# Forward pass of a Fourier, S5, attention and RWKV layer stack

A Trainium2 kernel in raw Bass, and a series of changes to it. Each change is traced through the code, then its result is given.

Instructions are recorded into one `Queue` per engine and played back in order; each recorded `op` increments its queue's semaphore by 1, and later work waits on (semaphore, count) tokens. The ACT, DVE and Pool queues are serial, so each `op` there also waits for that queue's previous count, while SP issues the DMAs, whose `Lane` semaphores rise by 16 per transfer. The operands of `gemm` are split into high and low float32r parts, PSUM is handed out as two rings of four banks with a `free` token each, and weight units are loaded into raw buffers ahead of use. `s5_prep` builds the S5 tables in the background during the first layer, and `s5`, `attention` and `mixers` take tiles from `ExitStack` blocks whose bytes are reused. `fence` makes the four compute engines wait on one another's counts, and on any DMA tokens it is given, before such a reuse.

## The inputs

The reference program's inputs, by name, type and shape:

~~~text
x: float32 [1, 512, 1024]
norm_mix_g: float32 [4, 1024]
norm_ffn_g: float32 [4, 1024]
fnet_w_out: float32 [2, 1024, 1024]
s5_lambda_re: float32 [1, 2, 64, 64]
s5_lambda_im: float32 [1, 2, 64, 64]
s5_log_dt: float32 [1, 2, 64]
s5_b_re: float32 [1, 2, 64, 64, 16]
s5_b_im: float32 [1, 2, 64, 64, 16]
s5_c_re: float32 [1, 2, 64, 16, 64]
s5_c_im: float32 [1, 2, 64, 16, 64]
s5_d: float32 [1, 1024]
s5_w_glu: float32 [1, 1024, 2048]
attn_w_qkv: float32 [1, 1024, 9216]
attn_q_gain: float32 [1, 3, 64]
attn_k_gain: float32 [1, 3, 64]
attn_w_o: float32 [1, 1024, 1024]
rel_bias: float32 [32, 48]
ffn_w_gate_up: float32 [4, 1024, 5632]
ffn_w_down: float32 [4, 2816, 1024]
norm_g_2: float32 [1, 1024]
w_in_2: float32 [1, 1024, 3652]
b_forget_2: float32 [1, 4]
rwkv_mu_2: float32 [1, 832]
rwkv_w0_2: float32 [1, 256]
rwkv_w2_2: float32 [1, 32, 256]
rwkv_a0_2: float32 [1, 256]
rwkv_a2_2: float32 [1, 32, 256]
rwkv_k_k_2: float32 [1, 256]
rwkv_k_a_2: float32 [1, 256]
rwkv_r_k_2: float32 [1, 4, 64]
rwkv_ln_g_2: float32 [1, 256]
rwkv_ln_b_2: float32 [1, 256]
lru_conv_w_2: float32 [1, 4, 256]
lru_conv_b_2: float32 [1, 256]
lru_w_a_2: float32 [1, 4, 64, 64]
lru_b_a_2: float32 [1, 256]
lru_w_x_2: float32 [1, 4, 64, 64]
lru_b_x_2: float32 [1, 256]
lru_lambda_2: float32 [1, 256]
w_out_2: float32 [1, 1024, 1024]
final_g_2: float32 [1024]
~~~

## The kernel

This version passes the check below. Parts that the changes do not touch are left out, as marked.

~~~python
from contextlib import ExitStack
import numpy as np
import concourse.bass as bass
from concourse import mybir
F32 = mybir.dt.float32
R32 = mybir.dt.float32r
ALU = mybir.AluOpType
ACT = mybir.ActivationFunctionType
AX = mybir.AxisListType.X
RAWS = 2
SLOTS = 3
UT = 16
class Queue:
    def __init__(self, sem, serial=False):
        self.sem, self.n, self.items, self.seen, self.serial = sem, 0, [], {}, serial
    def wait(self, *toks):
        for t in toks:
            if t is None:
                continue
            if isinstance(t, list):
                self.wait(*t)
                continue
            sem, val = t
            if self.seen.get(sem.name, 0) < val:
                self.seen[sem.name] = val
                self.items.append(lambda e, sem=sem, val=val: e.wait_ge(sem, val))
    def op(self, fn, *waits):
        self.wait(*waits)
        if self.serial and self.n:
            self.wait((self.sem, self.n))
        self.n += 1
        self.items.append(lambda e: fn(e).then_inc(self.sem, 1))
        return (self.sem, self.n)
    def raw(self, fn, *waits):
        self.wait(*waits)
        self.items.append(fn)
    def play(self, e):
        for f in self.items:
            f(e)
class Lane:
    def __init__(self, sem):
        self.sem, self.n = sem, 0
    def dma(self, q, out, in_, *waits):
        q.wait(*waits)
        self.n += 16
        q.items.append(lambda e: e.dma_start(out, in_).then_inc(self.sem, 16))
        return (self.sem, self.n)
def tt(q, out, a, b, op, *w):
    return q.op(lambda e: e.tensor_tensor(out, a, b, op), *w)
def ts(q, out, a, s1, s2, op0, op1, *w):
    if op1 is None:
        return q.op(lambda e: e.tensor_scalar(out, a, s1, None, op0), *w)
    return q.op(lambda e: e.tensor_scalar(out, a, s1, s2, op0, op1), *w)
def stt(q, out, a, s, b, op0, op1, *w):
    return q.op(lambda e: e.scalar_tensor_tensor(out=out, in0=a, scalar=s, in1=b, op0=op0, op1=op1), *w)
def cp(q, out, a, *w):
    return q.op(lambda e: e.tensor_copy(out, a), *w)
def red(q, out, a, op, *w):
    return q.op(lambda e: e.tensor_reduce(out, a, AX, op), *w)
def scan(q, out, a, b, init, op0, op1, *w):
    return q.op(lambda e: e.tensor_tensor_scan(out, a, b, init, op0, op1), *w)
def recip(q, out, a, *w):
    return q.op(lambda e: e.reciprocal(out, a), *w)
def mset(q, out, v, *w):
    return q.op(lambda e: e.memset(out, v), *w)
def act(q, out, a, f, *w, scale=1.0, bias=0.0, accum=None):
    if accum is not None:
        return q.op(lambda e: e.activation(out, a, f, bias=bias, scale=scale, accum_out=accum), *w)
    return q.op(lambda e: e.activation(out, a, f, bias=bias, scale=scale), *w)
def mm(q, out, lhsT, rhs, start, stop, *w):
    q.raw(lambda e: e.matmul(out, lhsT, rhs, start=start, stop=stop, skip_group_check=True), *w)
def mmt(q, out, lhsT, rhs, start, stop, *w):
    return q.op(lambda e: e.matmul(out, lhsT, rhs, start=start, stop=stop, skip_group_check=True), *w)
def tr(q, out, in_, ident, *w):
    q.raw(lambda e: e.transpose(out, in_, ident), *w)
def trt(q, out, in_, ident, *w):
    return q.op(lambda e: e.transpose(out, in_, ident), *w)
class Bank:
    def __init__(self, ap):
        self.ap, self.free = ap, None
class Banks:
    def __init__(self, banks):
        self.banks, self.n = banks, 0
    def next(self):
        b = self.banks[self.n % len(self.banks)]
        self.n += 1
        return b
class Core:
    def __init__(self, nc, ctx, dram):
        self.nc, self.ctx, self.dram = nc, ctx, dram
        self.PE, self.AC, self.DV, self.PO, self.SP = (
            Queue(ctx.enter_context(nc.semaphore(f"q_{n}")), n in ("act", "dve", "pool")) for n in ("pe", "act", "dve", "pool", "sp"))
        self.nlanes = 0
        self.ntmp = 0
        pb = [ctx.enter_context(nc.psum_tensor(f"ps{i}", [128, 512], F32)) for i in range(8)]
        self.gb = Banks([Bank(t[:, :]) for t in pb[0:4]])
        self.mb = Banks([Bank(t[:, :]) for t in pb[4:8]])
        self.raw = [self.sb(ctx, f"raw{i}", [128, 2048]) for i in range(RAWS)]
        self.wh = [self.sb(ctx, f"wh{i}", [128, 2048], R32) for i in range(SLOTS)]
        self.wl = [self.sb(ctx, f"wl{i}", [128, 2048], R32) for i in range(SLOTS)]
        self.rawlane = [self.lane() for _ in range(RAWS)]
        self.rawfree = [None] * RAWS
        self.wfree = [None] * SLOTS
        self.wready = [None] * SLOTS
        self.units = []
        self.nstaged = 0
        self.nloaded = 0
        self.loadtok = {}
        self.nsplit = 0
        self.used = 0
        self.bgs = []
        self.ft = []
    def sb(self, ctx, name, shape, dt=F32):
        self.ntmp += 1
        return ctx.enter_context(self.nc.sbuf_tensor(f"{name}_{self.ntmp}", shape, dt))
    def lane(self):
        self.nlanes += 1
        return Lane(self.ctx.enter_context(self.nc.semaphore(f"lane{self.nlanes}")))
    def load(self, upto):
        while self.nloaded < min(upto + 1, len(self.units)):
            i = self.nloaded
            s = i % RAWS
            src, _, ready = self.units[i]
            self.loadtok[i] = self.rawlane[s].dma(self.SP, self.raw[s][:, 0:src.shape[1]], src, self.rawfree[s], ready)
            self.nloaded += 1
# ... lines 126 to 143 left out
    def bg(self):
        for g in list(self.bgs):
            try:
                next(g)
            except StopIteration:
                self.bgs.remove(g)
# ... lines 150 to 160 left out
    def release(self, i, tok):
        t = self.units[i][1]
        if t is False:
            self.rawfree[i % RAWS] = tok
        else:
            self.wfree[t] = tok
    def fence(self, *dmas):
        qs = (self.PE, self.AC, self.DV, self.PO)
        toks = [(q.sem, q.n) for q in qs if q.n] + list(dmas)
        for q in qs:
            q.wait(*toks)
        self.ft = toks
class Tiles:
    def __init__(self, C):
        self.C, self.at, self.u = C, UT, None
# ... lines 176 to 211 left out
def norm(C, S, g, hf=None):
# ... lines 213 to 225 left out
    return a
def add_x(C, S, m, out, p, last=True):
    t = tt(C.DV, S.x[:, m, :], S.x[:, m, :], out.ap, ALU.add, p)
    out.free = t
    if last:
        square_in(C, S, m, t)
    return t
# ... lines 233 to 240 left out
def ffn(C, S, T, g):
    norm(C, S, g)
    NH = 11
    with ExitStack() as st:
        ah = C.sb(st, "ah", [128, NH, 512], R32)
        al = C.sb(st, "al", [128, NH, 512], R32)
        sg = [C.sb(st, f"sg{i}", [128, 512]) for i in range(2)]
        af = sg
        afree = [None, None]
        down = None
        for half in range(2):
            at = []
            for j in range(NH):
                i = j % 2
                bg, bu = C.gb.next(), C.gb.next()
                rhs = lambda k: (S.hh[:, k, :], S.hl[:, k, :], S.ht[k])
                C.PE.wait(bg.free)
                pg = gemm(C, T, bg.ap, rhs, 8)
                C.PE.wait(bu.free)
                pu = gemm(C, T, bu.ap, rhs, 8)
                if half == 1 and j == NH - 1:
                    S.hfree = pu
                a = act(C.AC, sg[i][:, :], bg.ap, ACT.Silu, pg, afree[i])
                bg.free = a
                m = tt(C.DV, af[i][:, :], sg[i][:, :], bu.ap, ALU.mult, a, pu)
                bu.free = m
                c = act(C.AC, ah[:, j, :], af[i][:, :], ACT.Copy, m, down)
                d = tt(C.DV, al[:, j, :], af[i][:, :], ah[:, j, :].bitcast(F32), ALU.subtract, c, down)
                afree[i] = d
                at.append([c, d])
                C.bg()
                C.bg()
            for m in range(8):
                b = C.gb.next()
                C.PE.wait(b.free)
                down = gemm(C, T, b.ap, lambda k: (ah[:, k, :], al[:, k, :], at[k]), NH)
                add_x(C, S, m, b, down, half == 1)
                C.bg()
        C.fence()
# ... lines 280 to 344 left out
TWO_PI_A = 6.28125
TWO_PI_B = 0.0019350051879882812
TWO_PI_C = 3.0199159819567e-07
ROUND = 12582912.0
def cmul(C, q, dr, di, ar, ai, br, bi, t, *w):
    a = tt(q, t[0], ar, br, ALU.mult, *w)
    b = tt(q, t[1], ai, bi, ALU.mult, *w)
    e = tt(q, t[2], ar, bi, ALU.mult, *w)
    f = tt(q, t[3], ai, br, ALU.mult, *w)
    g = tt(q, dr, t[0], t[1], ALU.subtract, a, b)
    return [g, tt(q, di, t[2], t[3], ALU.add, e, f)]
def s5_prep(C, S, st):
    d = C.dram
    D, A, P, PE = C.DV, C.AC, C.PO, C.PE
    lr = C.sb(st, "s5lr", [128, 64]); li = C.sb(st, "s5li", [128, 64]); dt = C.sb(st, "s5dt", [128, 64])
    E = C.sb(st, "s5E", [128, 2, 10, 64])
    G = C.sb(st, "s5G", [128, 2, 8, 64])
# ... lines 362 to 370 left out
    if True:
# ... lines 372 to 379 left out
        ai = tt(D, u[1], li[:, :], dt[:, :], ALU.mult, a)
        mg = act(A, u[2], u[0], ACT.Exp, ar)
        k = ts(D, u[3], u[1], float(1 / (2 * np.pi)), ROUND, ALU.mult, ALU.add, ai)
        k = ts(D, u[3], u[3], ROUND, None, ALU.subtract, None, k)
        k = stt(D, u[1], u[3], -TWO_PI_A, u[1], ALU.mult, ALU.add, k)
        k = stt(D, u[1], u[3], -TWO_PI_B, u[1], ALU.mult, ALU.add, k)
        k = stt(D, u[1], u[3], -TWO_PI_C, u[1], ALU.mult, ALU.add, k)
        k = ts(D, u[1], u[1], 3.1415925, -3.1415925, ALU.min, ALU.max, k)
        sn = act(A, u[4], u[1], ACT.Sin, k)
        s2 = act(A, u[5], u[1], ACT.Sin, k, scale=0.5)
        c = tt(D, u[5], u[5], u[5], ALU.mult, s2)
        c = ts(D, u[5], u[5], -2.0, 1.0, ALU.mult, ALU.add, c)
        p1 = [tt(D, pw[:, 0, 1, :], u[2], u[5], ALU.mult, c, mg), tt(D, pw[:, 1, 1, :], u[2], u[4], ALU.mult, sn)]
        p0 = [mset(D, pw[:, 0, 0, :], 1.0), mset(D, pw[:, 1, 0, :], 0.0)]
        yield
        p = p1
        for i in range(2, 9):
            j = i // 2
            p = cmul(C, D, pw[:, 0, i, :], pw[:, 1, i, :], pw[:, 0, j, :], pw[:, 1, j, :],
                     pw[:, 0, i - j, :], pw[:, 1, i - j, :], u, p)
        yield
        a = tt(D, u[0], lr[:, :], lr[:, :], ALU.mult, p)
        b = tt(D, u[1], li[:, :], li[:, :], ALU.mult, p)
        a = tt(D, u[0], u[0], u[1], ALU.add, a, b)
        a = recip(D, u[0], u[0], a)
        c = ts(D, li[:, :], li[:, :], -1.0, None, ALU.mult, None, b)
        b = [tt(D, lr[:, :], lr[:, :], u[0], ALU.mult, a), tt(D, li[:, :], li[:, :], u[0], ALU.mult, a, c)]
        c = ts(D, u[4], pw[:, 0, 1, :], -1.0, None, ALU.add, None, p)
        f = cmul(C, D, u[5], u[6], u[4], pw[:, 1, 1, :], lr[:, :], li[:, :], u, b, c)
        ends = []
        for i in range(10):
            for hf, s in ((0, i if i < 9 else 0), (1, 9 - i if i else 0)):
                ends.append(cp(P, E[64 * hf:64 * hf + 64, :, i, :], pw[64 * hf:64 * hf + 64, :, s, :], p, p0))
        e8 = [cp(D, S.l8r[:, 0, :], pw[:, 0, 8, :], p), cp(D, S.l8r[:, 1, :], pw[:, 0, 8, :], p),
              ts(D, S.l8i[:, 0, :], pw[:, 1, 8, :], -1.0, None, ALU.mult, None, p), cp(D, S.l8i[:, 1, :], pw[:, 1, 8, :], p)]
        yield
        for i in range(8):
            w = cmul(C, D, pw[:, 0, i, :], pw[:, 1, i, :], pw[:, 0, i, :], pw[:, 1, i, :], u[5], u[6], u, f, ends, e8)
            f = w
        for i in range(8):
            for hf, s in ((0, 7 - i), (1, i)):
                ends.append(cp(P, G[64 * hf:64 * hf + 64, :, i, :], pw[64 * hf:64 * hf + 64, :, s, :], w))
        S.l8t = e8
        yield
    bl = C.lane(); ol = C.lane(); wl = C.lane(); kl = C.lane()
    bfree = [ends[-1], w]
    cefree = wnfree = [ends[-1], w]
    wtfree = tkfree = None
    tfree = [ends[-1], w]
    for pc in range(16):
        b = bl.dma(C.SP, bc[:, :, :, :], d["s5bc"][pc], bfree)
        done = []
        for (tab, ns, cr, ci, out, fr) in ((E, 10, 2, 3, ce, cefree), (G, 8, 0, 1, wn, wnfree)):
            n = 4 * ns * 16
            v = [t.rearrange("p (g s x) -> p g s x", g=4, s=ns) for t in (t1[:, 0:n], t2[:, 0:n])]
            er, ei = (tab[:, r, :, 4 * pc:4 * pc + 4].rearrange("p s (g x) -> p g s x", x=1)
                      .broadcast_to([128, 4, ns, 16]) for r in range(2))
            xr, xi = (bc[:, r, :, :].rearrange("p g (s x) -> p g s x", s=1).broadcast_to([128, 4, ns, 16])
                      for r in (cr, ci))
            o = [out[:, r, :, :, :] for r in range(2)]
# ... lines 440 to 469 left out
        a = act(A, tk[:, :, 7:15, :], va, ACT.Copy, pm, wtfree)
        c = act(A, tk[:, :, 0:7, :], vb[:, :, 0:7, :], ACT.Copy, pm, wtfree)
        e = tt(D, tk[:, :, 7, :], tk[:, :, 7, :], vb[:, :, 7, :], ALU.add, a, c)
        ba.free, bb.free = a, e
        tkfree = kl.dma(C.SP, d["sK"][:, 960 * pc:960 * pc + 960], wt[0:16, :, :, :].rearrange("p g r x -> p (g r x)")[:, 0:960], e)
        yield
        for r in range(2):
            b4 = C.mb.next()
            PE.wait(b4.free)
            for g in range(4):
                pm = trt(PE, b4.ap[:, 128 * g:128 * g + 128], wn[:, r, g, :, :].rearrange("p s x -> p (s x)"), S.ident)
            b4.free = wc = act(A, wt[:, :, r, :], b4.ap.rearrange("p (g x) -> p g x", g=4), ACT.Copy, pm, tkfree)
        wnfree = pm
        cefree = [pm, o]
# ... lines 484 to 487 left out
    for t in range(8):
        dst = d["sT"][:, 16 * t:16 * t + 16, :].rearrange("u q (g x) -> q u g x", g=16)
        for un in range(4):
            tok = tl.dma(C.SP, dst[:, un, :, :], src[:, 16 * un:16 * un + 16, (7 - t) * 16:(7 - t) * 16 + 128], tkfree)
    S.prep = [cefree, wtfree, tok]
    yield
def s5(C, S, T, g):
    D, A, P, PE = C.DV, C.AC, C.PO, C.PE
    d = C.dram
    r = rstd(C, S)
    hl_ = C.lane()
    with ExitStack() as st:
        U = C.sb(st, "U", [128, 64, 64])
        H = C.sb(st, "H", [128, 64, 2, 64])
        hf = [C.sb(st, f"hf{i}", [128, 2, 8, 64]) for i in range(2)]
        dsk = C.sb(st, "dsk", [128, 64])
        s1 = C.sb(st, "s1", [128, 2, 64])
        s2 = C.sb(st, "s2", [128, 2, 64])
        dl = C.lane()
        dk = dl.dma(C.SP, dsk[:, :], d["s5d"], C.ft)
        fr = [None, None]
        lanes = [C.lane(), C.lane()]
        for k in range(8):
            i = k % 2
            v = lambda t: t.rearrange("p (m t) -> p m t", t=8)
            a = stt(D, S.ht_f[i][:, :].rearrange("p (t m) -> p m t", t=8), v(S.x[:, k, :]),
                    S.gains[:, 8 * g + k:8 * g + k + 1], v(S.rs[:, :]), ALU.mult, ALU.mult, r, fr[i], S.htffree[i])
            fr[i] = lanes[i].dma(C.SP, d["hx"][128 * k:128 * k + 128, :], S.ht_f[i][:, :], a)
        S.rsfree = a
        S.htffree = list(fr)
# ... lines 518 to 521 left out
        z = mset(P, H[:, 0, :, :], 0.0)
        vt = [z]
        for un in range(8):
            w, _, ready, idx = C.unit()
# ... lines 526 to 533 left out
            for ri in range(2):
                pv = bs[ri].ap.rearrange("p (g m) -> p m g", g=8)
                o = H[:, 1:64, ri, 8 * un:8 * un + 8]
                if ri == 0:
                    a = act(A, o[0:64], pv[0:64, 0:63, :], ACT.Copy, pm)
                    b = act(A, o[64:128], pv[64:128, 63:0:-1, :], ACT.Copy, pm)
                else:
                    a = cp(D, o[0:64], pv[0:64, 0:63, :], pm)
                    b = cp(D, o[64:128], pv[64:128, 63:0:-1, :], pm)
                bs[ri].free = b
                vt = vt[:1] + [a, b] if ri == 0 else vt + [a, b]
        pend = []
        for un in range(4):
            w, _, ready, idx = C.unit()
            wv = w[:, :].rearrange("p (g x) -> p g x", g=16)
            for h in range(2):
# ... lines 550 to 554 left out
                uv = U[:, 16 * un + 8 * h:16 * un + 8 * h + 8, :]
                ds = dsk[:, 16 * un + 8 * h:16 * un + 8 * h + 8].rearrange("p (g m) -> p g m", m=1).broadcast_to([128, 8, 64])
                a = tt(P, uv, uv, ds, ALU.mult, pm, dk)
                b.free = pm
                pend.append((b, uv, a))
                if len(pend) == 1:
                    pass
                bb, vv, aa = pend.pop(0)
                bb.free = tt(D, vv, vv, bb.ap.rearrange("p (g m) -> p g m", g=8), ALU.add, aa)
            C.release(idx, pm)
            C.load(idx + 2)
        ytok = bb.free
        hs = [(0, 32), (32, 64)]
        last = [vt, vt]
        for s in range(1, 64):
            toks = []
            for n, (a0, a1) in enumerate(hs):
                pr, cu = H[:, s - 1, :, a0:a1], H[:, s, :, a0:a1]
                a = tt(D, s1[:, :, a0:a1], pr, S.l8r[:, :, a0:a1], ALU.mult, last[n], S.l8t)
                b = tt(D, s2[:, :, a0:a1], H[:, s - 1, ::-1, a0:a1], S.l8i[:, :, a0:a1], ALU.mult, last[n])
                toks.append((a, b))
            for n, (a0, a1) in enumerate(hs):
                c = tt(D, s1[:, :, a0:a1], s1[:, :, a0:a1], H[:, s, :, a0:a1], ALU.add, toks[n][0])
                toks[n] = (c, toks[n][1])
            for n, (a0, a1) in enumerate(hs):
                last[n] = tt(D, H[:, s, :, a0:a1], s1[:, :, a0:a1], s2[:, :, a0:a1], ALU.add, *toks[n])
        hfree = [None, None]
        for un in range(8):
            i = un % 2
            w, _, ready, idx = C.unit()
            wv = w[:, :].rearrange("p (g r x) -> p g r x", g=8, r=2)
            hv = hf[i][:, :, :, :].rearrange("p r g m -> p m r g")
            hc = []
            for ri in range(2):
                q = A if ri == 0 else D
                for p0, sl in ((0, slice(0, 64)), (64, slice(63, None, -1))):
                    o, s_ = hf[i][p0:p0 + 64, ri, :, :].rearrange("p g m -> p m g"), H[p0:p0 + 64, sl, ri, 8 * un:8 * un + 8]
                    hc.append(act(A, o, s_, ACT.Copy, last[0], last[1], hfree[i]) if ri == 0 else
                              cp(D, o, s_, last[0], last[1], hfree[i]))
            b = C.gb.next()
            PE.wait(b.free, ready, hc)
            for gg in range(8):
                for ri in range(2):
                    pm = mmt(PE, b.ap[:, 64 * gg:64 * gg + 64], wv[:, gg, ri, :], hf[i][:, ri, gg, :], ri == 0, ri == 1)
            hfree[i] = pm
            C.release(idx, pm)
            C.load(idx + 2)
            uv = U[:, 8 * un:8 * un + 8, :]
            b.free = ytok = tt(D, uv, uv, b.ap.rearrange("p (g m) -> p g m", g=8), ALU.add, pm, ytok)
        yl = C.lane()
        hx = d["yx"].rearrange("(g q) (t m) -> t q g m", q=16, t=8)
        for t in range(8):
            yt = yl.dma(C.SP, hx[t], U[16 * t:16 * t + 16, :, :], ytok)
        C.fence(yt)
    with ExitStack() as st:
        yb = [C.sb(st, f"yb{i}", [128, 512]) for i in range(4)]
        gb = [C.sb(st, f"gb{i}", [128, 512]) for i in range(2)]
        sg = [C.sb(st, f"sgl{i}", [128, 512]) for i in range(2)]
        lanes = [C.lane() for _ in range(4)]
        yf = [None] * 4
        gf = [None] * 2
        S.ht = []
        for k in range(8):
            i = k % 4
            l = lanes[i].dma(C.SP, yb[i][:, :], d["yx"][128 * k:128 * k + 128, :], yt, yf[i])
            a = act(A, gb[k % 2][:, :], yb[i][:, :].rearrange("p (t m) -> p m t", t=8), ACT.Gelu_apprx_tanh, l, gf[k % 2])
            yf[i] = a
            c = act(A, S.hh[:, k, :], gb[k % 2][:, :], ACT.Copy, a, S.hfree)
            gf[k % 2] = tt(D, S.hl[:, k, :], gb[k % 2][:, :], S.hh[:, k, :].bitcast(F32), ALU.subtract, c, S.hfree)
            S.ht.append([c, gf[k % 2]])
# ... lines 625 to 641 left out
BW = [383, 255, 255]
BO = [0, 383, 638]
BN = 896
# ... lines 645 to 664 left out
def toeplitz(C, g, w):
    return bass.AP(C.dram["sB"].tensor, 128 * BO[g] + 127, [[BW[g] - 1, 128], [128 * BN, 16], [1, w]])
def natural(g, ap, b):
    n = (1, 4, 4)[g]
    if n == 1:
        return ap
    return ap.rearrange("p (c i) -> p i c", c=n) if b else ap.rearrange("p (i c) -> p i c", c=n)
def attention(C, S, T, g_):
    D, A, P, PE = C.DV, C.AC, C.PO, C.PE
    d = C.dram
    norm(C, S, g_)
    with ExitStack() as st:
# ... lines 677 to 683 left out
        with ExitStack() as s2:
            V = C.sb(s2, "V", [128, 5, 1024])
            qk = [[C.sb(s2, f"qk{i}{j}", [128, 512]) for j in range(2)] for i in range(2)]
            Pm = [C.sb(s2, f"Pm{i}", [128, 2, 4, 256]) for i in range(2)]
            PT = [C.sb(s2, f"PT{i}", [128, 512]) for i in range(4)]
# ... lines 689 to 706 left out
            def load_bias(g):
                w = 256 if g == 0 else 128
                return blane.dma(C.SP, bias[:, :, 0:w], toeplitz(C, g, w), lastbias, S.brow)
# ... lines 710 to 763 left out
            def scores(s):
                nonlocal lastbias
                g, c = s
                i = c % 2
                q, k = qk[i]
                tq, tk = stages[s][2], stages[s][3]
                w = 256 if g == 0 else 128
                per = 512 // w
                nt = []
                for h in range(2):
                    hd = 2 * c + h
                    r = slice(64 * h, 64 * h + 64)
                    mt = []
                    for b0 in range(0, 4, per):
                        bl = (0, 3) if g == 0 and b0 == 0 else (1, 2) if g == 0 else range(4)
                        b = C.mb.next()
                        PE.wait(b.free, tq, tk)
                        for n, x in enumerate(bl):
                            lo, hi = (max(0, 128 * x - 64), min(512, 128 * x + 192)) if g == 0 else (128 * x, 128 * x + 128)
                            o = w * n + (lo - (128 * x - 64) if g == 0 else 0)
                            p = mmt(PE, b.ap[:, o:o + hi - lo], q[r, 128 * x:128 * x + 128], k[r, lo:hi], True, True)
                        if g == 0 and b0 == 0:
                            u = [tt(D, Pm[i][:, h, 0, 64:256], b.ap[:, 64:256], bias[:, hd, 64:256], ALU.add, p, btok[g], pmfree[i]),
                                 tt(D, Pm[i][:, h, 3, 0:192], b.ap[:, 256:448], bias[:, hd, 0:192], ALU.add, p)]
                            mt.append(red(D, nmx[:, i, 4 * h:4 * h + 1], Pm[i][:, h, 0, 64:256], ALU.max, u[0], nmfree[i]))
                            mt.append(red(D, nmx[:, i, 4 * h + 3:4 * h + 4], Pm[i][:, h, 3, 0:192], ALU.max, u[1]))
                            u = u[1]
                        else:
                            x0, x1 = bl[0], bl[-1] + 1
                            bb = bias[:, hd:hd + 1, 0:w].broadcast_to([128, len(bl), w])
                            u = tt(D, Pm[i][:, h, x0:x1, 0:w], b.ap.rearrange("p (n w) -> p n w", w=w), bb, ALU.add,
                                   p, btok[g], pmfree[i])
                            mt.append(red(D, nmx[:, i, 4 * h + x0:4 * h + x1], Pm[i][:, h, x0:x1, 0:w], ALU.max, u, nmfree[i]))
                        b.free = u
                        lastbias = u
                    m = mst[:, g, :, hd:hd + 1].rearrange("p b x -> p (b x)")
                    a = cp(P, m, nmx[:, i, 4 * h:4 * h + 4], mt)
                    neg = ts(D, nmx[:, i, 4 * h:4 * h + 4], nmx[:, i, 4 * h:4 * h + 4], -1.0, None, ALU.mult, None, mt, a)
                    for x in range(4):
                        lo, hi = (64, 256) if g == 0 and x == 0 else (0, 192) if g == 0 and x == 3 else (0, w)
                        e = act(A, Pm[i][:, h, x, lo:hi], Pm[i][:, h, x, lo:hi], ACT.Exp, neg,
                                bias=nmx[:, i, 4 * h + x:4 * h + x + 1], accum=den[:, g, x, hd:hd + 1])
                    nt.append(e)
                qkfree[i] = [p, p]
                nmfree[i] = e
                stages[s] = nt
            def products(s):
                g, c = s
                i = c % 2
                O = C.gb.next()
                PE.wait(O.free)
                for h in range(2):
# ... lines 816 to 821 left out
                    for b0 in range(0, len(parts), 4):
# ... lines 823 to 835 left out
                        e = []
                        for a0, a1, n in cuts:
                            if npt[0] % 2:
                                e.append(act(A, PT[t][0:n, a0:a1], b.ap[0:n, a0:a1], ACT.Copy, p, ptfree[t]))
                            else:
                                e.append(cp(D, PT[t][0:n, a0:a1], b.ap[0:n, a0:a1], p, ptfree[t]))
                        b.free = e
                        for n, (x, c0, nk, vt) in enumerate(sub):
                            first = g != 0 or n % 2 == 0
                            p = mmt(PE, O.ap[64 * h:64 * h + 64, 128 * x:128 * x + 128], V[0:nk, vt, 64 * hd:64 * hd + 64],
                                    PT[t][0:nk, 128 * n:128 * n + 128], first, g != 0 or n % 2 == 1, e, vtok[g])
                        ptfree[t] = p
                pmfree[i] = p
                o = os_[i]
                O.free = act(A, natural(g, o[:, :], False), natural(g, O.ap, True), ACT.Copy, p, ofree[i])
                ofree[i] = olane[i].dma(C.SP, d["sA"][8 * g + c], o[:, :], O.free)
                return p
            for g in range(3):
                values(g)
                btok[g] = load_bias(g)
                for c in range(10):
                    if c < 8:
                        p = qkgemm((g, c))
                        headnorm((g, c), 0)
                    if c >= 2:
                        vfree = products((g, c - 2))
                    if c < 8:
                        headnorm((g, c), 1)
                        if c == 7 and g == 2:
                            S.hfree = p
                    if 1 <= c <= 8:
                        scores((g, c - 1))
            odt = list(ofree)
            C.fence(*odt)
        with ExitStack() as s2:
            mh = C.sb(s2, "mh", [128, 8, 512], R32)
            ml = C.sb(s2, "ml", [128, 8, 512], R32)
            sel = C.sb(s2, "sel", [16, 8, 128])
            M = C.sb(s2, "M", [16, 3, 512])
            E_ = C.sb(s2, "E_", [16, 3, 512])
            Q_ = C.sb(s2, "Q_", [16, 2, 512])
            dn = C.sb(s2, "dn", [16, 3, 512])
            ol = [C.sb(s2, f"ol{i}", [128, 3, 512]) for i in range(2)]
            l = C.lane()
            ts_ = l.dma(C.SP, sel[:, :, :], d["sel"], C.ft)
            t = []
            for src, dst in ((mst, M), (den, dn)):
                for g in range(3):
                    b = C.mb.next()
                    PE.wait(b.free)
                    for x in range(4):
                        p = trt(PE, b.ap[0:16, 128 * x:128 * x + 128], src[:, g, x, :], S.ident)
                    b.free = cp(D, natural(g, dst[:, g, :], False), natural(g, b.ap[0:16, :], True), p)
                    t.append(b.free)
            a = tt(D, Q_[:, 0, :], M[:, 0, :], M[:, 1, :], ALU.max, t)
            a = tt(D, Q_[:, 0, :], Q_[:, 0, :], M[:, 2, :], ALU.max, a)
            es = []
            for g in range(3):
                b_ = tt(D, E_[:, g, :], M[:, g, :], Q_[:, 0, :], ALU.subtract, a)
                es.append(act(A, M[:, g, :], E_[:, g, :], ACT.Exp, b_))
            f = []
            for g in range(3):
                f.append(tt(D, E_[:, g, :], M[:, g, :], dn[:, g, :], ALU.mult, es[g]))
            a = tt(D, Q_[:, 1, :], E_[:, 0, :], E_[:, 1, :], ALU.add, f)
            a = tt(D, Q_[:, 1, :], Q_[:, 1, :], E_[:, 2, :], ALU.add, a)
            a = recip(D, Q_[:, 0, :], Q_[:, 1, :], a)
            F_ = [tt(D, M[:, g, :], M[:, g, :], Q_[:, 0, :], ALU.mult, a, es) for g in range(3)]
            lanes = [C.lane(), C.lane()]
            ofr = [None, None]
            yt = []
            for c in range(8):
                i = c % 2
                for g in range(3):
                    lt = lanes[i].dma(C.SP, ol[i][:, g, :], d["sA"][8 * g + c], odt, ofr[i], C.ft)
                u = []
                for g in range(3):
# ... lines 912 to 916 left out
                x = tt(D, ol[i][:, 0, :], ol[i][:, 0, :], ol[i][:, 2, :], ALU.add, x)
                a = act(A, mh[:, c, :], ol[i][:, 0, :], ACT.Copy, x, F_)
                e = tt(D, ml[:, c, :], ol[i][:, 0, :], mh[:, c, :].bitcast(F32), ALU.subtract, a)
                ofr[i] = e
                yt.append([a, e])
            project(C, S, T, lambda k: (mh[:, k, :], ml[:, k, :], yt[k]))
            C.fence()
DEC = float(np.exp(-0.5))
(MU, W0, A0, KK, KA, RK, LG, LB, CW, CB, BA, BX, LM, BF) = (0, 7, 9, 11, 13, 15, 17, 19, 21, 29, 31, 33, 35, 37)
def mixers(C, S, T, g_):
    D, A, P, PE = C.DV, C.AC, C.PO, C.PE
# ... lines 928 to 930 left out
    with ExitStack() as st:
        G = C.sb(st, "G", [128, 8, 512])
# ... lines 933 to 941 left out
        F_ = [Fg[:, 516 * i:516 * i + 512] for i in range(6)]
        R = [C.sb(st, f"R{i}", [128, 512]) for i in range(18)]
        raw = C.sb(st, "rraw", [128, 513])
        pc = C.sb(st, "pc", [128, 8])
        ST = [C.sb(st, f"ST{i}", [128, 64]) for i in range(2)]
        SA = C.sb(st, "SA", [128, 128])
# ... lines 948 to 961 left out
        def pmm(bank, row, out, lhsT, rhs, start, stop, *w):
            if rowof.get(id(bank), (row, None))[0] != row:
                PE.wait(rowof[id(bank)][1])
            t = mmt(PE, out, lhsT, rhs, start, stop, *w)
            rowof[id(bank)] = (row, t)
            return t
        def take(bank):
            rowof.pop(id(bank), None)
            PE.wait(bank.free)
            return bank
        def proj():
            b = C.gb.next()
            PE.wait(b.free)
            return b, gemm(C, T, b.ap, hrhs, 8)
        def gated(m, y, *w):
            gate_tok[m] = tt(D, G[:, m, :], G[:, m, :], y, ALU.mult, gate_tok[m], *w)
            return gate_tok[m]
# ... lines 979 to 993 left out
        def rwkv(pp, rk_v):
# ... lines 995 to 997 left out
            def mix(n, dst):
                b, p = rk_v[n]
                a = act(A, raw[:, 1:513], b.ap, ACT.Copy, p, mixfree[0], zr)
                b.free = a
                c = tt(D, e_[:, :], raw[:, 0:512], raw[:, 1:513], ALU.subtract, a, wait0)
                c = stt(D, dst, e_[:, :], p1(MU + 2 * n + pp), raw[:, 1:513], ALU.mult, ALU.add, c)
                mixfree[0] = c
# ... lines 1005 to 1029 left out
            yield
            ex = act(A, be[:, :], c_[:, :], ACT.Exp, cs, wait0, scale=DEC)
            pv = tt(D, a_[:, :], c_[:, :], a_[:, :], ALU.subtract, cs)
            pv = act(A, a_[:, :], a_[:, :], ACT.Exp, pv, scale=-DEC)
            pf = act(A, c_[:, :], c_[:, :], ACT.Exp, ex, pv, scale=-DEC)
            pcd = cp(P, pc[:, :], half(c_)[:, :, 63:64].rearrange("p n x -> p (n x)"), pf, wait0)
            k1 = ts(D, T1[:, :], b_[:, :], -1.0, p1(KA + pp), ALU.add, ALU.mult, ta, wait0)
            k2 = stt(D, kp[:, :], T1[:, :], 1.0, kp[:, :], ALU.add, ALU.mult, k1)
            bo1 = stt(D, bo[:, :], rh[:, :], p1(RK + pp), kp[:, :], ALU.mult, ALU.mult, k2, tr_)
# ... lines 1039 to 1048 left out
            for l, r, o, mi in ((be, ka, LT, 7), (kp, ka, MT, 7), (be, rh, NB, 6), (kp, rh, NK, 6)):
                b = take(C.mb.next())
                for h in range(2):
                    for c in range(8):
                        rr_, o_ = slice(64 * h, 64 * h + 64), slice(64 * (c % 2), 64 * (c % 2) + 64)
                        x0 = 64 * (4 * h + c // 2)
                        p = pmm(b, h, b.ap[o_, x0:x0 + 64], l[rr_, 64 * c:64 * c + 64], r[rr_, 64 * c:64 * c + 64],
                                True, True, kp3, be3, ka3, rh3)
                b.free = x = tt(D, half(o), b.ap.rearrange("p (n x) -> p n x", x=64),
                                c2[:, mi:mi + 1, :].broadcast_to([128, 8, 64]), ALU.mult, p, tld)
                outs.append(x)
                yield
            tL, tM, tNB, tNK = outs
            tok = []
            for src, dst in ((vv, a_), (be, b_), (kp, c_), (ka, e_)):
                b = take(C.mb.next())
                for t in range(4):
                    p = trt(PE, b.ap[:, 128 * t:128 * t + 128], src[:, 128 * t:128 * t + 128], ident,
                            ka3, rh3, be3, bo2, m, pcd)
                b.free = x = act(A, dst[:, :], b.ap, ACT.Copy, p)
                tok.append(x)
            yield
# ... lines 1071 to 1073 left out
            def prod(l, r, o, *w):
                b = take(C.mb.next())
                for c, h in order:
                    p = pmm(b, c % 2, o(b.ap, c, h), l(c, h), r(c, h), True, True, *w)
                return b, p
            idb = c2[:, 8:9, :].broadcast_to([128, 8, 64])
            lm = lambda n: c2[:, n:n + 1, :].broadcast_to([128, 8, 64])
            bt = tt(P, half(BT), half(LT), lm(0), ALU.mult, tL)
            xt = tt(D, half(XT), idb, half(BT), ALU.subtract, bt)
            b, p = prod(lambda c, h: cb(BT, c, h), lambda c, h: c2[64 * (c % 2):64 * (c % 2) + 64, 8, :], cb, bt)
            b.free = xx = tt(D, half(X), idb, b.ap.rearrange("p (n x) -> p n x", x=64), ALU.subtract, p)
            for n in range(1, 6):
                bt = tt(P, half(BT), half(LT), lm(n), ALU.mult, p, xt)
                b, p = prod(lambda c, h: cb(BT, c, h), lambda c, h: cb(X, c, h), cb, bt, xx)
                b.free = t1 = act(A, T1[:, :], b.ap, ACT.Copy, p)
                yield
                b, p = prod(lambda c, h: cb(T1, c, h), lambda c, h: cb(XT, c, h), cb, t1, xt)
                if n < 5:
                    bb, p2 = prod(lambda c, h: cb(XT, c, h), lambda c, h: cb(T1, c, h), cb)
                    bb.free = xx = tt(D, X[:, :], X[:, :], bb.ap, ALU.subtract, p2)
                b.free = xt = tt(D, XT[:, :], XT[:, :], b.ap, ALU.subtract, p, p2)
                p = p2
                yield
            MV, XMV, XK, KV = LT, BT, X, T1
            b, p = prod(lambda c, h: cb(MT, c, h), lambda c, h: tb(a_, c, h), cb, tM, tok, xt)
            b.free = mv = act(A, MV[:, :], b.ap, ACT.Copy, p)
            yield
            b, p = prod(lambda c, h: cb(XT, c, h), lambda c, h: cb(MV, c, h), tb, mv)
            b.free = xm = act(A, XMV[:, :], b.ap, ACT.Copy, p)
            hb = lambda t, c, h: t[64 * h:64 * h + 64, 64 * c:64 * c + 64]
            b, p = prod(lambda c, h: tb(e_, c, h), lambda c, h: cb(XT, c, h), hb)
            b.free = xk = act(A, XK[:, :], b.ap, ACT.Copy, p)
            b, p = prod(lambda c, h: tb(c_, c, h), lambda c, h: tb(a_, c, h), hb)
            b.free = kv = tt(D, half(KV), b.ap.rearrange("p (n x) -> p n x", x=64),
                             pc[:, :].rearrange("p (n x) -> p n x", x=1).broadcast_to([128, 8, 64]), ALU.mult, p, pcd)
            yield
            s_ = mset(D, ST[0][:, :], 0.0, wait0)
            Y = take(C.gb.next())
# ... lines 1112 to 1211 left out
        V = Fg[:, 1032:1032 + 1024].rearrange("p (t x) -> p t x", t=4)
        Pm = [Fg[:, 2056:2056 + 512], Fg[:, 2568:2568 + 512]]
        PTt, E1 = S.ht_f, S.sq
        NEGC, NEGS, ONS = (c2[:, 9 + 2 * i:11 + 2 * i, :].rearrange("p a b -> p (a b)") for i in range(3))
        state = {"pm": [lfree, lfree], "pt": [S.htffree[0], S.htffree[1]], "e1": [S.sqfree[0], S.sqfree[1]], "qk": lfree, "v": lfree}
        cnt = [0]
        def attend(kind):
# ... lines 1219 to 1230 left out
            for pp in range(2):
# ... lines 1232 to 1235 left out
                O = take(C.gb.next())
# ... lines 1237 to 1328 left out
def _tiles(w, cols=None):
    K, M = w.shape
    t = w.reshape(K // 128, 128, M // 128, 128).transpose(2, 0, 1, 3)
    return t.reshape(-1, 128, 128)
def _units(t):
    pad = -len(t) % 16
    if pad:
        t = np.concatenate([t, np.zeros((pad, 128, 128), t.dtype)])
    return t.reshape(-1, 16, 128, 128).transpose(0, 2, 1, 3).reshape(-1, 128, 2048)
# ... lines 1338 to 1356 left out
def _glu(w):
    v = _tiles(w[:, :1024]).reshape(8, 8, 128, 128)
    g = _tiles(w[:, 1024:]).reshape(8, 8, 128, 128)
    return _units(np.stack([v, g], 1).reshape(-1, 128, 128))
def _s5(I):
    def dn(a):
        return np.ascontiguousarray(a[0].transpose(0, 2, 1).reshape(128, 64))
    def bcl(a, ax):
        return a[0].transpose(ax).reshape(128, 16, 4, 16)
# ... lines 1366 to 1381 left out
    def bucket(rel):
        n = np.abs(rel)
        sign = (rel > 0).astype(np.int32) * 16
        large = 8 + (np.log(np.maximum(n, 1) / 8) / math.log(1024 / 8) * 8).astype(np.int32)
        large = np.minimum(large, 15)
        return sign + np.where(n < 8, n, large)
# ... lines 1388 to 1408 left out
    def v(a):
        return a.reshape(8, 128, 256).transpose(1, 0, 2).reshape(1, 128, 2048)
    def qk(q, k):
        return _units(_tiles(np.concatenate([q[:, 0:128], k[:, 0:128], q[:, 128:], k[:, 128:]], 1)))
    def rkv(p):
        return np.concatenate([rw[:, 256 * i + 128 * p:256 * i + 128 * p + 128] for i in range(3)], 1)
# ... lines 1415 to 1418 left out
    def put(c, a, n):
        p[:, c:c + n] = a.reshape(n, 128).T
# ... lines 1421 to 1445 left out
WEIGHTS = (("dft", 2), ("f0", 4), ("ffn0", 33), ("glu", 8), ("ffn1", 33), ("qkv", 36), ("wo", 4), ("ffn2", 33),
# ... lines 1447 to 1449 left out
def two_model_stack(nc, d):
# ... lines 1451 to 1454 left out
    for nm, shape in (("sW", [8, 128, 2048]), ("sT", [4, 128, 2048]), ("sO", [8, 128, 2048]), ("sK", [16, 64 * 240]),
                      ("hx", [1024, 512]), ("yx", [1024, 512]), ("sB", [16, 128 * BN]), ("sA", [24, 128, 512])):
        d[nm] = nc.dram_tensor(nm, shape, F32).ap()
    ctx = ExitStack()
    with ctx:
        C = Core(nc, ctx, d)
        S = State()
        S.x = C.sb(ctx, "x", [128, 8, 512])
        S.hh = C.sb(ctx, "hh", [128, 8, 512], R32)
        S.hl = C.sb(ctx, "hl", [128, 8, 512], R32)
        S.ssq = C.sb(ctx, "ssq", [128, 512])
        S.rs = C.sb(ctx, "rs", [128, 512])
        S.sq = [C.sb(ctx, f"sq{i}", [128, 512]) for i in range(2)]
        S.ht_f = [C.sb(ctx, f"htf{i}", [128, 512]) for i in range(2)]
        S.gains = C.sb(ctx, "gains", [128, 80])
        S.cst = C.sb(ctx, "cst", [128, 384])
        S.cdh = C.sb(ctx, "cdh", [128, 256], R32)
        S.cdl = C.sb(ctx, "cdl", [128, 256], R32)
        S.l8r = C.sb(ctx, "l8r", [128, 2, 64])
        S.l8i = C.sb(ctx, "l8i", [128, 2, 64])
        ep = C.sb(ctx, "eps", [128, 2])
        S.eps, S.epg = ep[:, 0:1], ep[:, 1:2]
        S.ident, S.ones, S.bones = S.cst[:, 0:128], S.cst[:, 128:256], S.cst[:, 256:384]
        S.ssqfree = S.rsfree = S.hfree = None
        S.sqfree, S.htffree = [None, None], [None, None]
        S.x2 = [S.ssq, S.rs]
        def add(*names):
            for i in range(off[names[0]], off[names[-1]] + dict(WEIGHTS)[names[-1]]):
                C.units.append((d["w"][i], True, None))
        T = Tiles(C)
        xl, cl = C.lane(), C.lane()
        for m in range(8):
# ... lines 1487 to 1495 left out
        te = mset(C.PO, S.eps, 1e-6)
        a = act(C.AC, S.cdh[:, :], cd, ACT.Copy, te)
        S.cdt = tt(C.DV, S.cdl[:, :], cd, S.cdh[:, :].bitcast(F32), ALU.subtract, a)
        S.htffree = [S.cdt, None]
        add("dft", "ffn0")
        pst = ExitStack()
        C.bgs.append(s5_prep(C, S, pst))
        C.bg()
        fourier(C, S, T, 0)
        ffn(C, S, T, 4)
        while C.bgs:
            C.bg()
        C.fence(S.prep)
        pst.close()
        for nm, k in (("sW", 8), ("sT", 4), ("sO", 8)):
            for i in range(k):
                C.units.append((d[nm][i], False, S.prep))
        add("glu", "ffn2")
        add("dft")
        add("f3", "wout2")
        s5(C, S, T, 1)
        with ExitStack() as st:
            bias_rows(C, S, st)
            ffn(C, S, T, 5)
            C.fence(S.brow)
        attention(C, S, T, 2)
        ffn(C, S, T, 6)
# ... lines 1523 to 1525 left out
        C.SP.wait(last_norm(C, S, 9))
        block = ctx.enter_context(nc.Block())
        @block.sync
        def _(e):
            C.SP.play(e)
        @block.scalar
        def _(e):
            C.AC.play(e)
        @block.vector
        def _(e):
            C.DV.play(e)
        @block.gpsimd
        def _(e):
            C.PO.play(e)
        @block.tensor
        def _(e):
            C.PE.play(e)
# ... lines 1543 to 1565 left out
def kernel(**inputs):
# ... lines 1567 to 1570 left out
    d = {k: nc.dram_tensor(f"in_{k}", v.shape, mybir.dt.from_np(v.dtype), kind="ExternalInput").ap()
         for k, v in arrays.items()}
    d["out"] = nc.dram_tensor("out_0", (8, 128, 512), F32, kind="ExternalOutput").ap()
# ... lines 1574 to 1577 left out
~~~

## The check

Each version is built for the chip and then run in the instruction-level simulator with its race detector on. The run must end, and the outputs must be finite and agree with the reference within bounds. A version can fail by a data race (a PSUM bank conflict among them), a semaphore race, a deadlock, NaN or inf, wrong values, a read of memory that it has not written, or a refusal by the build. The simulator fills memory that was never written with NaN and refuses most reads of bytes that still belong to an earlier tile.

## Change 1, to the kernel above

~~~diff
--- before.py
+++ after.py
@@ -13,6 +13,7 @@
 class Queue:
     def __init__(self, sem, serial=False):
         self.sem, self.n, self.items, self.seen, self.serial = sem, 0, [], {}, serial
+        self.explog = False
     def wait(self, *toks):
         for t in toks:
             if t is None:
@@ -410,8 +411,8 @@
         for i in range(10):
             for hf, s in ((0, i if i < 9 else 0), (1, 9 - i if i else 0)):
                 ends.append(cp(P, E[64 * hf:64 * hf + 64, :, i, :], pw[64 * hf:64 * hf + 64, :, s, :], p, p0))
-        e8 = [cp(D, S.l8r[:, 0, :], pw[:, 0, 8, :], p), cp(D, S.l8r[:, 1, :], pw[:, 0, 8, :], p),
-              ts(D, S.l8i[:, 0, :], pw[:, 1, 8, :], -1.0, None, ALU.mult, None, p), cp(D, S.l8i[:, 1, :], pw[:, 1, 8, :], p)]
+        e8 = [cp(D, S.l8[:, 0, 0, :], pw[:, 0, 8, :], p), cp(D, S.l8[:, 0, 1, :], pw[:, 0, 8, :], p),
+              cp(D, S.l8[:, 1, 0, :], pw[:, 1, 8, :], p), ts(D, S.l8[:, 1, 1, :], pw[:, 1, 8, :], -1.0, None, ALU.mult, None, p)]
         yield
         for i in range(8):
             w = cmul(C, D, pw[:, 0, i, :], pw[:, 1, i, :], pw[:, 0, i, :], pw[:, 1, i, :], u[5], u[6], u, f, ends, e8)
@@ -501,8 +502,7 @@
         H = C.sb(st, "H", [128, 64, 2, 64])
         hf = [C.sb(st, f"hf{i}", [128, 2, 8, 64]) for i in range(2)]
         dsk = C.sb(st, "dsk", [128, 64])
-        s1 = C.sb(st, "s1", [128, 2, 64])
-        s2 = C.sb(st, "s2", [128, 2, 64])
+        s1 = C.sb(st, "s1", [128, 2, 2, 64])
         dl = C.lane()
         dk = dl.dma(C.SP, dsk[:, :], d["s5d"], C.ft)
         fr = [None, None]
@@ -564,20 +564,19 @@
             C.release(idx, pm)
             C.load(idx + 2)
         ytok = bb.free
+        last = [[vt, (D.sem, D.n)]] * 2
+        D.serial = False
         hs = [(0, 32), (32, 64)]
-        last = [vt, vt]
         for s in range(1, 64):
             toks = []
             for n, (a0, a1) in enumerate(hs):
-                pr, cu = H[:, s - 1, :, a0:a1], H[:, s, :, a0:a1]
-                a = tt(D, s1[:, :, a0:a1], pr, S.l8r[:, :, a0:a1], ALU.mult, last[n], S.l8t)
-                b = tt(D, s2[:, :, a0:a1], H[:, s - 1, ::-1, a0:a1], S.l8i[:, :, a0:a1], ALU.mult, last[n])
-                toks.append((a, b))
+                pr = H[:, s - 1:s, :, a0:a1].broadcast_to([128, 2, 2, a1 - a0])
+                toks.append(tt(D, s1[:, :, :, a0:a1], pr, S.l8[:, :, :, a0:a1], ALU.mult, last[n], S.l8t))
             for n, (a0, a1) in enumerate(hs):
-                c = tt(D, s1[:, :, a0:a1], s1[:, :, a0:a1], H[:, s, :, a0:a1], ALU.add, toks[n][0])
-                toks[n] = (c, toks[n][1])
+                toks[n] = tt(D, s1[:, 0, :, a0:a1], s1[:, 0, :, a0:a1], H[:, s, :, a0:a1], ALU.add, toks[n])
             for n, (a0, a1) in enumerate(hs):
-                last[n] = tt(D, H[:, s, :, a0:a1], s1[:, :, a0:a1], s2[:, :, a0:a1], ALU.add, *toks[n])
+                last[n] = tt(D, H[:, s, :, a0:a1], s1[:, 0, :, a0:a1], s1[:, 1, ::-1, a0:a1], ALU.add, toks[n])
+        D.serial = True
         hfree = [None, None]
         for un in range(8):
             i = un % 2
@@ -1470,8 +1469,7 @@
         S.cst = C.sb(ctx, "cst", [128, 384])
         S.cdh = C.sb(ctx, "cdh", [128, 256], R32)
         S.cdl = C.sb(ctx, "cdl", [128, 256], R32)
-        S.l8r = C.sb(ctx, "l8r", [128, 2, 64])
-        S.l8i = C.sb(ctx, "l8i", [128, 2, 64])
+        S.l8 = C.sb(ctx, "l8", [128, 2, 2, 64])
         ep = C.sb(ctx, "eps", [128, 2])
         S.eps, S.epg = ep[:, 0:1], ep[:, 1:2]
         S.ident, S.ones, S.bones = S.cst[:, 0:128], S.cst[:, 128:256], S.cst[:, 256:384]
~~~

The scan in s5 computes its four products with one multiply from S.l8 into a single s1 buffer, and D.serial is off while the scan's steps are recorded. Two things are to be checked: whether the signs and the reversed row of S.l8 and s1 give the same complex product as before, and whether explicit tokens order every DVE access to s1 and H that depends on another.

`e8` puts the real part of the eighth power in `S.l8[:, 0, 0, :]` and `S.l8[:, 0, 1, :]`, the imaginary part in `S.l8[:, 1, 0, :]` and its negative in `S.l8[:, 1, 1, :]`. With `pr` broadcast over the first axis, row 0 of `s1` becomes (hr·lr, hi·lr) and row 1 becomes (hr·li, −hi·li). The last add reads `s1[:, 1, ::-1, a0:a1]`, so the real part receives −hi·li and the imaginary part hr·li, the products that `s2` held.

Each half runs a chain: the multiply waits `last[n]`, the in-place add waits the multiply, and the final add waits that add. The next multiply waits the final add, so `s1` is rewritten after its last read and `H[:, s - 1]` is read after its write. Halves touch columns 0–31 and 32–63 of `s1`, `H` and `S.l8` and share no bytes. VectorE's queue is strict FIFO (the Trainium skill, "PSUM — Partial Sum Buffer"), so a count covers all earlier ops. The first step waits `vt`, `(D.sem, D.n)` and `S.l8t`; after `D.serial = True` the next DVE op waits for all 378.

Verdict: it passes the check.

Result: the version passed the check.

## Change 2, to the kernel above

~~~diff
--- before.py
+++ after.py
@@ -887,6 +887,7 @@
                         p = trt(PE, b.ap[0:16, 128 * x:128 * x + 128], src[:, g, x, :], S.ident)
                     b.free = cp(D, natural(g, dst[:, g, :], False), natural(g, b.ap[0:16, :], True), p)
                     t.append(b.free)
+            dn = ml[0:16, 0:3, :].bitcast(F32)
             a = tt(D, Q_[:, 0, :], M[:, 0, :], M[:, 1, :], ALU.max, t)
             a = tt(D, Q_[:, 0, :], Q_[:, 0, :], M[:, 2, :], ALU.max, a)
             es = []
@@ -1083,7 +1084,7 @@
             b, p = prod(lambda c, h: cb(BT, c, h), lambda c, h: c2[64 * (c % 2):64 * (c % 2) + 64, 8, :], cb, bt)
             b.free = xx = tt(D, half(X), idb, b.ap.rearrange("p (n x) -> p n x", x=64), ALU.subtract, p)
             for n in range(1, 6):
-                bt = tt(P, half(BT), half(LT), lm(n), ALU.mult, p, xt)
+                bt = tt(P, half(BT), half(LT), lm(n), ALU.mult, p)
                 b, p = prod(lambda c, h: cb(BT, c, h), lambda c, h: cb(X, c, h), cb, bt, xx)
                 b.free = t1 = act(A, T1[:, :], b.ap, ACT.Copy, p)
                 yield
~~~

After the transposed maxima and denominators are copied out, attention rebinds dn to a view of ml, and rwkv's Pool multiply into BT drops its wait on xt. Two things are to be checked: whether the dn rows that the multiply into E_ reads hold the copied denominators, and whether the DVE read of BT that makes XT precedes Pool's rewrite at n = 1.

The tuple in `for src, dst in ((mst, M), (den, dn)):` is built before the rebinding, so the copied denominators go into the old `dn` tile. Afterwards `dn` names `ml[0:16, 0:3, :]`, and `tt(D, E_[:, g, :], M[:, g, :], dn[:, g, :], ALU.mult, es[g])` reads it. The write to `ml` comes later on DVE, as `e = tt(D, ml[:, c, :], ...)` in the loop over `c`.

`V` opens the first `s2` block with 20,480 bytes per partition, and `mh` opens the second with 16,384. So `ml` starts 4,096 bytes before the end of `V`, and `ml[:, 0, :]` lies on bytes that still belong to `V`. The simulator refuses that read at g = 0. On a chip the product would take leftover bytes as denominators and the group weights would be wrong.

Dropping `xt` is a second fault: DVE's subtract reads `BT`, while Pool's rewrite at n = 1 waits only on PE's `p`. It sits in `mixers`, which is not among the calls printed ahead of `attention(C, S, T, 2)`, so the read of `ml` is met first.

Verdict: it reads memory that it has not written, or goes out of bounds.

Result: the version read memory that it had not written, or went out of bounds.

~~~text
RuntimeError: Attempt to read data for sbuf tensor ml_88 (id: 93) accessed memory that's potentially conflicting with
  - V_73 (line 115, 
~~~

## Change 3, on top of change 1

~~~diff
--- before.py
+++ after.py
@@ -65,6 +65,12 @@
 def mset(q, out, v, *w):
     return q.op(lambda e: e.memset(out, v), *w)
 def act(q, out, a, f, *w, scale=1.0, bias=0.0, accum=None):
+    if f in (ACT.Exp, ACT.Ln):
+        if not q.explog:
+            q.raw(lambda e: e.preload_act_table_set("natural_log_exp_and_others"))
+        q.explog = True
+    elif f not in (ACT.Copy, ACT.Identity, ACT.Abs, ACT.Square):
+        q.explog = False
     if accum is not None:
         return q.op(lambda e: e.activation(out, a, f, bias=bias, scale=scale, accum_out=accum), *w)
     return q.op(lambda e: e.activation(out, a, f, bias=bias, scale=scale), *w)
@@ -564,9 +570,8 @@
             C.release(idx, pm)
             C.load(idx + 2)
         ytok = bb.free
-        last = [[vt, (D.sem, D.n)]] * 2
-        D.serial = False
         hs = [(0, 32), (32, 64)]
+        last = [vt, vt]
         for s in range(1, 64):
             toks = []
             for n, (a0, a1) in enumerate(hs):
~~~

act now preloads a table set before an Exp or Ln when q.explog is unset, and the s5 scan starts from vt with D.serial left on. Two things are to be checked: whether q.explog matches the set active at each activation in the ACT queue's order, and whether the scan's accesses to s1 and H stay ordered once the D.sem token is gone from last.

`q.explog` changes while `act` records, and the ACT queue plays its items in that same order on an engine whose queue is strict FIFO. An Exp or Ln with the flag unset gets a preload directly ahead of it; Silu, Sin and Gelu_apprx_tanh clear the flag. The preloaded set holds exp, ln and abs, and copy and identity are in every set. The back end also puts a load before every activation that needs one (the Trainium skill, "ScalarE: Activation LUTs"), so a Square that changed the set would cost a load and no values. The preload goes through `raw`, which adds no increment, so all ACT tokens keep their counts.

With `D.serial` left on, every DVE `op` waits `(self.sem, self.n)`, the count of the DVE op before it. That covers each read and rewrite of `s1` and `H` between steps, and all DVE work ahead of the first step. `vt` still brings Pool's memset and ACT's copies into `H`, and `S.l8t` the table. ACT's later reads of `H` wait `last[0]` and `last[1]`.

Verdict: it passes the check.

Result: the version passed the check.

## Change 4, to the kernel above

This one passes the check and is taken as given; a later change starts from it.

~~~diff
--- before.py
+++ after.py
@@ -1505,7 +1505,7 @@
         ffn(C, S, T, 4)
         while C.bgs:
             C.bg()
-        C.fence(S.prep)
+        C.fence()
         pst.close()
         for nm, k in (("sW", 8), ("sT", 4), ("sO", 8)):
             for i in range(k):
~~~

## Change 5, to the kernel above

~~~diff
--- before.py
+++ after.py
@@ -13,6 +13,7 @@
 class Queue:
     def __init__(self, sem, serial=False):
         self.sem, self.n, self.items, self.seen, self.serial = sem, 0, [], {}, serial
+        self.explog = False
     def wait(self, *toks):
         for t in toks:
             if t is None:
@@ -64,6 +65,12 @@
 def mset(q, out, v, *w):
     return q.op(lambda e: e.memset(out, v), *w)
 def act(q, out, a, f, *w, scale=1.0, bias=0.0, accum=None):
+    if f in (ACT.Exp, ACT.Ln):
+        if not q.explog:
+            q.raw(lambda e: e.preload_act_table_set("natural_log_exp_and_others"))
+        q.explog = True
+    elif f not in (ACT.Copy, ACT.Identity, ACT.Abs, ACT.Square):
+        q.explog = False
     if accum is not None:
         return q.op(lambda e: e.activation(out, a, f, bias=bias, scale=scale, accum_out=accum), *w)
     return q.op(lambda e: e.activation(out, a, f, bias=bias, scale=scale), *w)
~~~

act now records a preload of natural_log_exp_and_others before an Exp or Ln when q.explog is unset, and other functions outside a short list clear the flag. Two things are to be checked: whether q.explog agrees with the active set at each point of the ACT queue, and whether Copy, Identity, Abs and Square run correctly under that set without replacing it.

The flag lives on the queue and is updated at record time, and `play` runs the same list from front to back. Recording order is therefore ACT's order, with background generators included, since they append to that one list. In `s5_prep` an Exp that finds the flag unset gets the preload, and the Sin that follows clears it; in `ffn` every Silu clears it, so the next Exp or Ln preloads again. The preload is a `raw` item without `then_inc`: `q.n` stays in step with the semaphore. ScalarE's queue is strict FIFO, so the preload keeps its place among the activations.

`natural_log_exp_and_others` contains both exp and ln. Copy and identity are present in every table set, and abs is in this one, so they run under it and leave it active. Square is not among the functions named as present everywhere, but the compiler back end places a load before any activation whose function is missing, and again before the next Exp if the set then active lacks it. A flag that disagrees with the active set then costs a table load, and every activation still evaluates its own function.

Verdict: it passes the check.

Result: the version passed the check.

## Change 6, on top of change 3

~~~diff
--- before.py
+++ after.py
@@ -570,8 +570,9 @@
             C.release(idx, pm)
             C.load(idx + 2)
         ytok = bb.free
+        last = [[vt, (D.sem, D.n)]] * 2
+        D.serial = False
         hs = [(0, 32), (32, 64)]
-        last = [vt, vt]
         for s in range(1, 64):
             toks = []
             for n, (a0, a1) in enumerate(hs):
~~~

The s5 scan again starts from vt plus the latest D.sem token and turns D.serial off until its 63 steps are recorded. Two things are to be checked: whether explicit tokens order each read and rewrite of s1 and H between DVE steps of the same half, and whether the first step and the operations after D.serial = True wait for the DVE work before them.

Per step and half there are three DVE ops. The multiply reads `H[:, s - 1:s, :, a0:a1]` and writes all of that half's `s1`; it waits `last[n]`, the previous step's final add, which wrote that `H` row and was the last reader of `s1`. The in-place add waits the multiply. The final add waits the in-place add, which had read `H[:, s, :, a0:a1]` before it is overwritten, and whose count also lies past the multiply that wrote `s1[:, 1]`. VectorE works in FIFO order, so each count covers the ops before it. The two halves use disjoint columns of `s1` and `H`.

For s = 1 each half waits `vt`, which holds Pool's memset and the last ACT and DVE copies into `H`. Both queues were serial, so those counts cover all eight units. `(D.sem, D.n)` adds every DVE op recorded so far, and `S.l8t` the table. After `D.serial = True` the next DVE copy waits for the count of all 63 × 6 = 378 scan ops, and ACT's copies name `last[0]` and `last[1]`.

Verdict: it passes the check.

Result: the version passed the check.

## Change 7, on top of change 4

~~~diff
--- before.py
+++ after.py
@@ -605,7 +605,7 @@
         hx = d["yx"].rearrange("(g q) (t m) -> t q g m", q=16, t=8)
         for t in range(8):
             yt = yl.dma(C.SP, hx[t], U[16 * t:16 * t + 16, :, :], ytok)
-        C.fence(yt)
+        C.fence()
     with ExitStack() as st:
         yb = [C.sb(st, f"yb{i}", [128, 512]) for i in range(4)]
         gb = [C.sb(st, f"gb{i}", [128, 512]) for i in range(2)]
@@ -1505,7 +1505,7 @@
         ffn(C, S, T, 4)
         while C.bgs:
             C.bg()
-        C.fence()
+        C.fence(S.prep)
         pst.close()
         for nm, k in (("sW", 8), ("sT", 4), ("sO", 8)):
             for i in range(k):
~~~

The fence before pst.close() takes S.prep again, while the fence that ends s5's first block no longer takes yt, the token of the stores from U to yx. Two things are to be checked: whether every write to yb, gb and sgl over U's bytes follows those stores, and whether S.prep covers all DMAs still using s5_prep's buffers when they are released.

The eight stores from `U` share the lane `yl`, so `yt` is 8 × 16 = 128 and is reached only when all have landed. `yb`, `gb` and `sgl` together take 16,384 bytes per partition, the size of `U`. Each load into `yb` passes `yt` to `lanes[i].dma`, so SP waits for 128 before it issues the first one. ACT writes `gb` after waiting `l`, the token of such a load. DVE then waits `c`, which follows ACT's write. Both queues are serial, so later writes to `sgl` from ACT or DVE also come after the stores; the lines that write `sgl` are left out, and Pool could not take its input from PSUM there.

`S.prep` is `[cefree, wtfree, tok]`. `cefree` and `wtfree` are the tokens that writers of `ce` and `tk` wait on before reuse, so they name the last users of those buffers. The transfers behind `tok` wait `tkfree`, the last store through `kl`, and ACT's copies into `wt` wait it too. `fence` also saves the list in `C.ft`, so SP waits on it before loading `dsk`. The released bytes are idle by then.

Verdict: it passes the check.

Result: the version passed the check.
